# A change to a kernel

A Trainium2 kernel in raw Bass for eight cores. Each change is traced through the code before it is run; then its result is given, and at the end why.

## The inputs

From the reference program:

~~~python
D_MODEL = 1024
BATCH = 16
SEQ = 256
DEPTH = 1
DEC_BATCH = 8
DEC_SEQ = 1024
PAST_LEN = 512
GRID_W = 64
N_DIFF_HEADS = 6
DIFF_HEAD_DIM = 64
DIFF_V_DIM = 2 * DIFF_HEAD_DIM
N_FOURIER_HEADS = 4
FOURIER_HEAD_DIM = 64
D_FOURIER = N_FOURIER_HEADS * FOURIER_HEAD_DIM
D_ATTN = N_DIFF_HEADS * DIFF_V_DIM
D_MIX = D_FOURIER + D_ATTN
D_QK = N_DIFF_HEADS * 2 * DIFF_HEAD_DIM
D_IN = D_FOURIER + 2 * D_QK + D_ATTN
D_FF = 2816
CONV_W = 3
ROPE_THETA = 10000.0
EPS = 1e-6
Q_BLOCK = 128
def setup_inputs(seed: int = 0) -> dict:
    key = jax.random.key(seed)
    ks = jax.random.split(key, 26)
    f32 = jnp.float32
    def nrm(k, shape, s):
        return jax.random.normal(k, shape, f32) * s
    return {
        'x_prompt': nrm(ks[0], (BATCH, SEQ, D_MODEL), 1.0),
        'x_sample': nrm(ks[1], (DEC_BATCH, DEC_SEQ, D_MODEL), 1.0),
        'cache_k': nrm(ks[2], (DEC_BATCH, DEPTH, N_DIFF_HEADS, PAST_LEN, 2, DIFF_HEAD_DIM), 1.0),
        'cache_v': nrm(ks[3], (DEC_BATCH, DEPTH, N_DIFF_HEADS, PAST_LEN, DIFF_V_DIM), 1.0),
        'c': nrm(ks[4], (DEC_BATCH, D_MODEL), 1.0),
        'c_ctx': nrm(ks[5], (D_MODEL,), 1.0),
        'norm1_g': 1.0 + nrm(ks[6], (DEPTH, D_MODEL), 0.02),
        'norm2_g': 1.0 + nrm(ks[7], (DEPTH, D_MODEL), 0.02),
        'w_ada': nrm(ks[8], (DEPTH, D_MODEL, 6 * D_MODEL), 0.5 * D_MODEL ** -0.5),
        'b_ada': nrm(ks[9], (DEPTH, 6 * D_MODEL), 0.02),
        'w_in': nrm(ks[10], (DEPTH, D_MODEL, D_IN), D_MODEL ** -0.5),
        'q_norm_g': 1.0 + nrm(ks[11], (DEPTH, DIFF_HEAD_DIM), 0.02),
        'k_norm_g': 1.0 + nrm(ks[12], (DEPTH, DIFF_HEAD_DIM), 0.02),
        'lam_q1': nrm(ks[13], (DEPTH, DIFF_HEAD_DIM), 0.1),
        'lam_k1': nrm(ks[14], (DEPTH, DIFF_HEAD_DIM), 0.1),
        'lam_q2': nrm(ks[15], (DEPTH, DIFF_HEAD_DIM), 0.1),
        'lam_k2': nrm(ks[16], (DEPTH, DIFF_HEAD_DIM), 0.1),
        'subln_g': 1.0 + nrm(ks[17], (DEPTH, DIFF_V_DIM), 0.02),
        'w_out': nrm(ks[18], (DEPTH, D_MIX, D_MODEL), D_MIX ** -0.5),
        'w_gate': nrm(ks[19], (DEPTH, D_MODEL, D_FF), D_MODEL ** -0.5),
        'w_up': nrm(ks[20], (DEPTH, D_MODEL, D_FF), D_MODEL ** -0.5),
        'conv_w': nrm(ks[21], (DEPTH, CONV_W, D_FF), CONV_W ** -0.5),
        'conv_b': nrm(ks[22], (DEPTH, D_FF), 0.02),
        'w_down': nrm(ks[23], (DEPTH, D_FF, D_MODEL), D_FF ** -0.5),
    }
~~~

## The kernel

This version passes the check below. Parts that the changes do not touch are left out, as marked.

~~~python
import numpy as np
import ml_dtypes
import concourse.bass as bass
import concourse.mybir as mybir
from concourse.bass_utils import run_bass_kernel_spmd
from contextlib import ExitStack
F32 = mybir.dt.float32
BF16 = mybir.dt.bfloat16
AF = mybir.ActivationFunctionType
ALU = mybir.AluOpType
D = 1024
H = 6
DFF = 2816
NFC = DFF // 128
EPS = 1e-6
LAM_INIT = 0.8 - 0.6 * 1.0
NCORES = 8
NTOK = 1536
NV = 171
V_BADA, V_N1, V_N2, V_CS, V_CC, V_CW, V_CB, V_QG, V_KG, V_SG = 0, 48, 56, 64, 72, 80, 146, 168, 169, 170
def build_nc():
    nc = bass.Bass("TRN2", target_bir_lowering=False)
    def din(name, shape, dt=F32):
        return nc.dram_tensor(name, list(shape), dt, kind="ExternalInput").ap()
    def dout(name, shape, dt=F32):
        return nc.dram_tensor(name, list(shape), dt, kind="ExternalOutput").ap()
# ... lines 27 to 36 left out
    w_down = din("w_down", [8, 128, NFC, 128])
    c_bf = din("c_bf", [128, 4, 128], BF16)
    c_rope = din("c_rope", [128, 2, 1024])
    c_dftc = din("c_dftc", [128, 256], BF16)
    c_dfts = din("c_dfts", [128, 8, 2048], BF16)
    c_dftp = din("c_dftp", [128, 2, 512], BF16)
    yT = dout("yT", [128, 3, 8, 512])
    nkT = dout("nkT", [128, H, 512])
    nv = dout("nv", [2, H, 256, 128])
    es = ExitStack()
    with es:
        def sb(name, shape, dt=F32):
            return es.enter_context(nc.sbuf_tensor(name, list(shape), dt))
        def sem(name):
            return es.enter_context(nc.semaphore(name))
        ps_all = es.enter_context(nc.psum_tensor("ps_all", [128, 4096], F32))
        def bank(i, n=512, off=0):
            return ps_all[:, i * 512 + off: i * 512 + off + n]
        vec = sb("vec", [128, NV])
        cbf = sb("cbf", [128, 4, 128], BF16)
# ... lines 57 to 62 left out
        lamb = sb("lamb", [128, 256])
        epsc = sb("epsc", [128, 1])
        tmp16 = sb("tmp16", [128, 3, 16])
        dftc = sb("dftc", [128, 256], BF16)[:]
        dftp = sb("dftp", [128, 2, 512], BF16)[:]
        lamjunk = sb("lamjunk", [128, 128])
        R0 = 73728
        ARENA_BYTES = R0 + 129024
        arena = sb("arena", [128, ARENA_BYTES // 4])
        def carve(off, shape, dt=F32):
            n = 1
            for s_ in shape[1:]:
                n *= s_
            if dt == F32:
                assert off + 4 * n <= ARENA_BYTES
                ap = arena[:, off // 4: off // 4 + n]
            else:
                assert off + 2 * n <= ARENA_BYTES
                ap = arena[:, off // 4: off // 4 + n // 2].bitcast(BF16)
            if len(shape) == 3:
                ap = ap.rearrange("p (a b) -> p a b", a=shape[1])
            elif len(shape) == 4:
                ap = ap.rearrange("p (a b c) -> p a b c", a=shape[1], b=shape[2])
            return ap
        x = [carve(b * 16384, [128, 8, 512]) for b in range(3)]
        hT = carve(49152, [128, 8, NTOK], BF16)
        mixT = hT
# ... lines 90 to 94 left out
        V_own = carve(R0, [128, 12, 768], BF16)
        qT = carve(R0 + 18432, [128, 6, NTOK], BF16)
        kT_own = carve(R0 + 36864, [128, 6, NTOK], BF16)
        xfT = carve(R0 + 55296, [128, 2, NTOK], BF16)
        win_slots = [carve(R0 + 61440 + i * 8192, [128, 8, 512], BF16) for i in range(3)]
        sq_r = [carve(R0 + 86016 + i * 1024, [128, 512], BF16) for i in range(2)]
        qnb_r = [carve(R0 + 88064 + i * 1024, [128, 512], BF16) for i in range(2)]
# ... lines 102 to 107 left out
        kst_r = [carve(R0 + 118784 + i * 2048, [128, 512]) for i in range(2)]
        kT_cache = carve(R0 + 122880, [128, 6, 512], BF16)
        V_cache = carve(R0 + 61440, [128, 4, 768], BF16)
        dfts = carve(R0 + 67584, [128, 8, 2048], BF16)
        u_tok = carve(R0 + 100352, [128, 12, 512], BF16)
        E_r = [carve(R0 + 67584 + i * 2048, [128, 2, 512], BF16) for i in range(3)]
        o3 = R0 + 73728
        zcS = [carve(o3 + i * 2048, [128, 512]) for i in range(2)]; o3 += 4096
# ... lines 116 to 120 left out
        NPS = 3
# ... lines 122 to 130 left out
        NGU = 6
# ... lines 132 to 146 left out
        d_rope, d_dftc, d_dftp, d_dfts, d_vc, d_wout, d_ck = [
            sem("d_" + n) for n in ("rope", "dftc", "dftp", "dfts", "vc", "wout", "ck")]
# ... lines 149 to 166 left out
        pj_mm = sem("pj_mm")
        xf_cp = sem("xf_cp")
# ... lines 169 to 176 left out
        t2_ok = sem("t2_ok")
        qk_ok = sem("qk_ok")
        kc_ok = sem("kc_ok")
        v_mm = sem("v_mm")
# ... lines 181 to 184 left out
        fu_eva = sem("fu_eva")
        fu_evd = sem("fu_evd")
        f2_mm = sem("f2_mm")
        f2_eva = sem("f2_eva")
        f2_evd = sem("f2_evd")
        qk_mm = sem("qk_mm")
        e_ok = sem("e_ok")
        av_mm = sem("av_mm")
        ab_a = sem("ab_a")
# ... lines 194 to 222 left out
        units = []
# ... lines 224 to 227 left out
        NU = len(units)
        def q_unit(i):
            return units[i][1:] if 0 <= i < NU and units[i][0] == "q" else None
        def rope_no(u):
            return sum(1 for x_ in range(6, u) if order[x_][1] < 2)
        def rope_before(u):
            last = [x_ for x_ in range(6, u - 1) if order[x_][1] < 2 and x_ % 2 == u % 2]
            return rope_no(last[-1]) + 1 if last else 0
        def kp_no(u):
            return sum(1 for x_ in range(6, u) if order[x_][1] == 2 and order[x_][0] >= 8)
        def last_unit(g):
            return max(u for u in range(42) if order[u][0] // 4 == g)
# ... lines 240 to 242 left out
        for gi, (hh, q0, nq, p_) in enumerate(groups):
# ... lines 244 to 246 left out
        NA = len(aun)
# ... lines 248 to 274 left out
        def means_before(t, banks):
            done = [x[1] for u in range(max(0, t - 2)) for x in fin_at[u] if x[0] == "c1" and mean_bank[x[1]] in banks]
            return max(done) + 1 if done else 0
        def fin_bufs(g):
            if groups[g][2] == 256:
                s_ = g % NPS
                return zcP[0][s_], zcP[1][s_], ocP[0][s_], ocP[1][s_], ofP[s_], osqP[s_], olnP[s_]
            return zcS[0], zcS[1], ocS[0], ocS[1], ofS, osqS, olnS
        def oz_banks(g):
            if groups[g][2] == 256:
                bO, bZ = (4, 5) if g % 2 == 0 else (6, 7)
                return bank(bO, 256, 0), bank(bO, 256, 256), bank(bZ, 256, 0), bank(bZ, 256, 256)
            return bank(4), bank(5), bank(6), bank(7)
        def k_tile(g, ti):
            hh, q0, nq, p_ = groups[g]
            j = 8 + 2 * p_ + ti if nq == 256 else ti
            if nq == 512 and ti >= 8:
                return kT_cache[:, hh, (ti - 8) * 128:(ti - 7) * 128]
            return kT_own[:, hh, j * 128:(j + 1) * 128]
        def v_tile(g, ti):
            hh, q0, nq, p_ = groups[g]
            j = 8 + 2 * p_ + ti if nq == 256 else ti
            if nq == 512 and ti >= 8:
                return V_cache[:, ti - 8, hh * 128:(hh + 1) * 128]
            return V_own[:, j, hh * 128:(hh + 1) * 128]
        f2 = [(fc, [8 + 2 * p_, 9 + 2 * p_], dftp, 256, 1024 + 256 * p_, 0, 256) for p_ in range(2) for fc in range(2)] \
            + [(fc, list(range(8)), dfts, 1024, 0, c0, 512) for fc in range(2) for c0 in (0, 512)]
        def ffn_bank(f, i):
            return (6 * f + i) % 8
        def taps(ap, a, e):
            return ap[:, 1024:1536].rearrange("p (s t) -> p s t", s=2)[:, :, a:e]
        def pe_program(h):
            def ada_part(j, slots, landed, done, bk):
                for qq in range(4):
                    h.wait_ge(landed[qq], done)
                    for c2 in range(2):
                        c = 2 * qq + c2
                        for k in range(8):
                            ins = h.matmul(bank(bk, 2, 2 * c), slots[qq][:, k, c2 * 128:(c2 + 1) * 128], sT[:, k, :], start=(k == 0), stop=(k == 7))
                    ins.then_inc(ada_mm, 1)
            def sumsq1(b):
                h.wait_ge(sq1_ok, 2 * b + 2)
                for k in range(8):
                    ins = h.matmul(bank(b), ones_bf, sq1[:, k, :], start=(k == 0), stop=(k == 7))
                ins.then_inc(ss1_mm, 1)
            h.wait_ge(d_cbf, 16)
            h.wait_ge(s_pre, 3)
# ... lines 322 to 326 left out
            for t in range(NU + 4):
                d = q_unit(t - 4)
                if d and d[0] >= 2 and d[1] < 2:
# ... lines 330 to 332 left out
                    if w > 0:
                        h.wait_ge(t2_ok, w)
                    h.matmul(bank(5), perm, qnb_r[u % 2], start=True, stop=True).then_inc(rot_mm, 1)
                c_ = q_unit(t - 2)
                if c_ and c_[0] >= 2:
# ... lines 338 to 340 left out
                    if v >= 2:
                        h.wait_ge(ln_ok, v - 1)
                    h.matmul(bank(3 + u % 2), blk64, sq_r[u % 2], start=True, stop=True).then_inc(ms_mm, 1)
                if t >= NU:
                    continue
                step = units[t]
                if step[0] == "q":
# ... lines 348 to 354 left out
                    if 3 <= u < 9:
                        h.wait_ge(xf_cp, u - 2)
                    if u >= 9:
                        h.wait_ge(qn_ok, u - 8)
                    for k in range(8):
                        ins = h.matmul(bank(u % 3), win_slots[g % 3][:, k, mc * 128:(mc + 1) * 128], hT[:, k, b * 512:(b + 1) * 512],
                                       start=(k == 0), stop=(k == 7))
                    ins.then_inc(pj_mm, 1)
                else:
                    j = step[1]
# ... lines 365 to 368 left out
            for i in range(12):
# ... lines 370 to 379 left out
                for k in range(8):
                    ins = h.matmul(bank(B7), hT[:, k, i * 128:(i + 1) * 128], win_slots[1][:, k, :], start=(k == 0), stop=(k == 7))
                ins.then_inc(v_mm, 1)
            h.wait_ge(d_dftc, 16)
            h.wait_ge(xf_cp, 6)
            h.wait_ge(qn_ok, 36)
            for i in range(12):
                if i == 3:
                    h.wait_ge(v_eva, 12)
                    h.wait_ge(v_evd, 12)
                if i >= 4 and i % 2 == 0:
                    h.wait_ge(fu_eva, i // 2 - 1)
                if i >= 4 and i % 2 == 1:
                    h.wait_ge(fu_evd, i // 2 - 1)
                for fc in range(2):
                    ins = h.matmul(bank(i % 4, 256, fc * 256), xfT[:, fc, i * 128:(i + 1) * 128], dftc, start=True, stop=True)
                ins.then_inc(fu_mm, 1)
            h.wait_ge(fu_eva, 6)
            h.wait_ge(fu_evd, 6)
            h.wait_ge(d_dftp, 16)
            for n, (fc, tiles, table, ns, tok0, c0, ncol) in enumerate(f2):
                if n == 4:
                    h.wait_ge(d_dfts, 16)
                if n >= 4 and n % 2 == 0:
                    h.wait_ge(f2_evd, n // 2 - 1)
                if n >= 4 and n % 2 == 1:
                    h.wait_ge(f2_eva, n // 2 - 1)
                idx = 0
                for jl, j in enumerate(tiles):
                    for cs in range(2):
                        ins = h.matmul(bank(n % 4, ncol), u_tok[:, j, fc * 256 + cs * 128: fc * 256 + cs * 128 + 128],
                                       table[:, jl, cs * ns + c0: cs * ns + c0 + ncol], start=(idx == 0), stop=(idx == 2 * len(tiles) - 1))
                        idx += 1
                ins.then_inc(f2_mm, 1)
            def mean_of(g, u):
                nq = groups[g][2]
                h.wait_ge(f_sq, g + 1)
                if mean_bank[g] < 4:
                    h.wait_ge(e_ok, min(u + 2, NA))
                else:
                    h.wait_ge(ab_d, aun[u][0])
                    if g > 0:
                        h.wait_ge(f_ln, g)
                h.matmul(bank(mean_bank[g], nq), mean128, fin_bufs(g)[5], start=True, stop=True).then_inc(f_mm, 1)
            h.wait_ge(qk_ok, 24)
            h.wait_ge(kc_ok, 6)
            h.wait_ge(d_ck, 16)
            h.wait_ge(f2_eva, 4)
            h.wait_ge(f2_evd, 4)
            h.wait_ge(v_cast, 4)
            for t in range(NA + 2):
                if t < NA:
# ... lines 432 to 440 left out
                    h.matmul(bank(pr[0], nq), kt[0:64, :], qT[0:64, hh, q0:q0 + nq], start=True, stop=True)
                    h.matmul(bank(pr[1], nq), kt[64:128, :], qT[64:128, hh, q0:q0 + nq], start=True, stop=True).then_inc(qk_mm, 1)
                u = t - 2
                if u < 0:
# ... lines 445 to 460 left out
                E = E_r[u % 3]
# ... lines 462 to 478 left out
            def sumsq2(j):
                h.wait_ge(sq2_ok, j + 1)
                if j % 8 == 0 and j >= 16:
                    h.wait_ge(ln2_ok, j // 8 - 1)
                h.matmul(bank(4 + (j // 8) % 2), ones_bf, sq2[j % 3], start=(j % 8 == 0), stop=(j % 8 == 7)).then_inc(ss2_mm, 1)
# ... lines 484 to 513 left out
            def up_block(f, b):
                if f == 0:
                    h.wait_ge(ln2_ok, 2 if b < 2 else 3)
                elif b == 2:
                    h.wait_ge(uT_ok, 3 * (f - 1) + 1)
                for k in range(8):
                    ins = h.matmul(bank(ffn_bank(f, 3 + b)), wu_r[f % NGU][:, k, :], hT[:, k, b * 512:(b + 1) * 512], start=(k == 0), stop=(k == 7))
                ins.then_inc(u_mm, 1)
# ... lines 522 to 547 left out
        def down_bank(j):
            return (6 * NFC + j) % 8
        def act_program(h):
# ... lines 551 to 554 left out
            def rstd_of(b):
                h.wait_ge(ss1_mm, b + 1)
                h.activation(out=rstd1[b], in_=bank(b), func=AF.Ln, scale=1.0 / D, bias=epsc[:]).then_inc(ln1_ok, 1)
                h.wait_ge(ln1_ok, b + 1)
                h.activation(out=rstd1[b], in_=rstd1[b], func=AF.Exp, scale=-0.5).then_inc(rs1_ok, 1)
            def h_odd(b):
                cnd = 0 if b < 2 else 1
                h.wait_ge(xn_ok, b + 1)
                if b == 0:
                    h.wait_ge(s_G, 1)
                    h.wait_ge(ada_ev, 2)
                for k in range(5, 8):
                    h.activation(out=hT[:, k, b * 512:(b + 1) * 512], in_=xn[b][:, k, :], func=AF.Identity,
                                 scale=G1[:, k, cnd:cnd + 1], bias=mods[:, 0, k, cnd:cnd + 1]).then_inc(h_a, 1)
# ... lines 569 to 579 left out
            for t in range(NU + 4):
# ... lines 581 to 592 left out
                if s_:
                    m, b, u = s_
                    h.wait_ge(pj_mm, u + 1)
                    if m < 2:
                        h.activation(out=xfT[:, m, b * 512:(b + 1) * 512], in_=bank(u % 3), func=AF.Copy).then_inc(xf_cp, 1)
                    else:
                        v = u - 6
                        if v >= 2:
                            h.wait_ge(ms_mm, v - 1)
                        h.activation(out=sq_r[u % 2], in_=bank(u % 3), func=AF.Square).then_inc(sq_ok, 1)
                if c_ and c_[0] >= 2:
                    m, b, u = c_
                    if b < 2:
                        h.wait_ge(qn_ok, u - 5)
                        if rope_before(u) > 0:
                            h.wait_ge(rot_mm, rope_before(u))
                        h.activation(out=qnb_r[u % 2], in_=qn_r[u % 2], func=AF.Copy).then_inc(cast_ok, 1)
                    elif m >= 8:
                        h.wait_ge(qn_ok, u - 5)
                        h.activation(out=kT_own[:, m - 8, 1024:1536], in_=kst_r[(m - 8) % 2], func=AF.Copy).then_inc(kc_ok, 1)
            for i in range(12):
                B6 = 6 if i % 2 == 0 else 3
                h.wait_ge(v_mm, i + 1)
                if i < 8:
                    h.activation(out=V_own[:, i, 0:256], in_=bank(B6, 256), func=AF.Copy).then_inc(v_eva, 1)
                else:
                    if i >= 10:
                        h.wait_ge(v_cast, i - 9)
                        h.wait_ge(d_nv[i % 2], 16)
                    h.activation(out=vst_r[i % 2][:, 0:256], in_=bank(B6, 256), func=AF.Copy).then_inc(v_eva, 1)
            h.wait_ge(v_cast, 4)
            h.wait_ge(qk_ok, 24)
            for i in range(0, 12, 2):
                h.wait_ge(fu_mm, i + 1)
                h.activation(out=u_tok[:, i, :], in_=bank(i % 4), func=AF.Copy).then_inc(fu_eva, 1)
            for n, (fc, tiles, table, ns, tok0, c0, ncol) in enumerate(f2):
                if n % 2 == 1:
                    h.wait_ge(f2_mm, n + 1)
                    h.activation(out=mixT[:, fc, tok0 + c0: tok0 + c0 + ncol], in_=bank(n % 4, ncol), func=AF.Copy).then_inc(f2_eva, 1)
            def fin(what, g):
                nq = groups[g][2]
                Z0, Z1, O0, O1, OF, OSQ, OLN = fin_bufs(g)
                if what == "c1":
                    h.wait_ge(f_of, g + 1)
                    h.activation(out=OSQ, in_=OF, func=AF.Square).then_inc(f_sq, 1)
                else:
                    h.wait_ge(f_mm, g + 1)
                    h.activation(out=OLN, in_=bank(mean_bank[g], nq), func=AF.Ln, bias=epsc[:]).then_inc(f_ln, 1)
                    h.wait_ge(f_ln, g + 1)
                    h.activation(out=OLN, in_=OLN, func=AF.Exp, scale=-0.5).then_inc(f_rs, 1)
            for t in range(NA + 2):
                b_ = t - 1
                if 0 <= b_ < NA:
# ... lines 646 to 648 left out
                    E = E_r[b_ % 3]
# ... lines 650 to 660 left out
                if last:
                    Z0, Z1, O0, O1, OF, OSQ, OLN = fin_bufs(g)
                    bO0, bO1, bZ0, bZ1 = oz_banks(g)
                    h.wait_ge(av_mm, u + 1)
                    if nq == 256:
                        if g == 0:
                            h.wait_ge(f2_mm, 8)
                        if g >= NPS:
                            h.wait_ge(f_of, g - NPS + 1)
                        h.activation(out=Z0, in_=bZ0, func=AF.Ln).then_inc(fzl, 1)
# ... lines 671 to 675 left out
                    else:
                        if g >= 13:
                            h.wait_ge(f_of, g)
                        h.activation(out=Z1, in_=bZ1, func=AF.Ln).then_inc(fzl, 1)
                        h.activation(out=O0, in_=bO0, func=AF.Copy).then_inc(ab_a, 1)
                        h.wait_ge(fzl, g + 1)
                        h.activation(out=Z1, in_=Z1, func=AF.Exp, scale=-1.0).then_inc(fz, 1)
# ... lines 683 to 686 left out
            def norm2(b):
                cnd = 0 if b < 2 else 1
                h.wait_ge(ss2_mm, 8 * b + 8)
                if b == 2:
                    h.wait_ge(xn2_ok, 8)
                h.activation(out=rstd2[b % 2], in_=bank(4 + b % 2), func=AF.Ln, scale=1.0 / D, bias=epsc[:]).then_inc(ln2_ok, 1)
                h.wait_ge(ln2_ok, b + 1)
                h.activation(out=rstd2[b % 2], in_=rstd2[b % 2], func=AF.Exp, scale=-0.5).then_inc(rs2_ok, 1)
            def h2_odd(b, k):
                cnd = 0 if b < 2 else 1
                h.wait_ge(xn2_ok, 8 * b + k + 1)
                h.activation(out=hT[:, k, b * 512:(b + 1) * 512], in_=xn2[k % 2], func=AF.Identity,
                             scale=G2[:, k, cnd:cnd + 1], bias=mods[:, 3, k, cnd:cnd + 1]).then_inc(h2_a, 1)
# ... lines 700 to 725 left out
        def dve_program(h):
# ... lines 727 to 739 left out
            h.wait_ge(s_pre, 4)
            h.tensor_reduce(out=lam_t[:, 0:2], in_=lamjunk[:].rearrange("p (a b) -> p a b", a=2), axis=mybir.AxisListType.X, op=ALU.add).then_inc(s_pre, 1)
            h.wait_ge(s_cexp, 2)
            h.tensor_tensor(out=lam_t[:, 4:5], in0=lam_t[:, 2:3], in1=lam_t[:, 3:4], op=ALU.subtract).then_inc(s_pre, 1)
            h.wait_ge(s_pre, 6)
            h.tensor_scalar(out=lam_t[:, 5:6], in0=lam_t[:, 4:5], scalar1=LAM_INIT, scalar2=-1.0, op0=ALU.add, op1=ALU.mult).then_inc(s_pre, 1)
            h.tensor_scalar(out=lam_t[:, 6:7], in0=vec[:, V_SG:V_SG + 1], scalar1=1.0 - LAM_INIT, scalar2=None, op0=ALU.mult).then_inc(s_pre, 1)
            def ada_mods(g, j):
                h.wait_ge(ada_mm, 4 * g + 4)
                bk = (6, 7)[g] if g < 2 else 6 + j % 2
                h.tensor_tensor(out=mods[:, j, :, :], in0=bank(bk, 16).rearrange("p (c t) -> p c t", t=2),
                                in1=vec[:, V_BADA + j * 8:V_BADA + j * 8 + 8].unsqueeze(2).to_broadcast([128, 8, 2]), op=ALU.add).then_inc(ada_ev, 1)
            def scale_of(Gm, j, vcol, evicted):
                h.wait_ge(ada_ev, evicted)
                h.scalar_tensor_tensor(out=Gm[:], in0=mods[:, j, :, :], scalar=1.0, in1=vec[:, vcol:vcol + 8].unsqueeze(2).to_broadcast([128, 8, 2]),
                                       op0=ALU.add, op1=ALU.mult).then_inc(s_G, 1)
            def xn_of(b):
                h.wait_ge(rs1_ok, b + 1)
                h.tensor_tensor(out=xn[b], in0=x[b], in1=rstd1[b].unsqueeze(1).to_broadcast([128, 8, 512]), op=ALU.mult).then_inc(xn_ok, 1)
            def h_even(b):
                cnd = 0 if b < 2 else 1
                h.wait_ge(xn_ok, b + 1)
                for k in range(5):
                    h.tensor_scalar(out=hT[:, k, b * 512:(b + 1) * 512], in0=xn[b][:, k, :], scalar1=G1[:, k, cnd:cnd + 1],
                                    scalar2=mods[:, 0, k, cnd:cnd + 1], op0=ALU.mult, op1=ALU.add).then_inc(h_d, 1)
            xn_of(0)
            ada_mods(0, 1)
# ... lines 767 to 772 left out
            h_even(1)
            xn_of(2)
            h_even(2)
            h.wait_ge(d_rope, 16)
            for t in range(NU + 4):
                d = q_unit(t - 4)
                if d and d[0] >= 2 and d[1] < 2:
# ... lines 780 to 785 left out
                    h.wait_ge(t1_ok, w + 1)
                    h.tensor_tensor(out=qn_r[r], in0=bank(5), in1=sinT[:, b * 512:(b + 1) * 512], op=ALU.mult).then_inc(t2_ok, 1)
                    h.wait_ge(t2_ok, w + 1)
                    h.tensor_tensor(out=dst[:, hh, b * 512:(b + 1) * 512], in0=t1_r[r], in1=qn_r[r], op=ALU.add).then_inc(qk_ok, 1)
                c_ = q_unit(t - 2)
                if c_ and c_[0] >= 2:
# ... lines 792 to 802 left out
                    else:
                        w = rope_no(u)
                        if rope_before(u) > 0:
                            h.wait_ge(qk_ok, rope_before(u))
                        h.scalar_tensor_tensor(out=qn_r[r], in0=bank(u % 3), scalar=gcol, in1=ln_r[r], op0=ALU.mult, op1=ALU.mult).then_inc(qn_ok, 1)
                        h.wait_ge(qn_ok, u - 5)
                        h.tensor_tensor(out=t1_r[r], in0=qn_r[r], in1=cosT[:, b * 512:(b + 1) * 512], op=ALU.mult).then_inc(t1_ok, 1)
                if t < NU and units[t][0] == "ada":
                    ada_mods(units[t][1], units[t][1])
            for i in range(12):
                B7 = 7 if i % 2 == 0 else 4
                h.wait_ge(v_mm, i + 1)
                if i < 8:
                    h.tensor_copy(out=V_own[:, i, 256:768], in_=bank(B7)).then_inc(v_evd, 1)
# ... lines 817 to 822 left out
                    h.wait_ge(v_eva, i + 1)
                    h.tensor_copy(out=V_own[:, i, :], in_=vst).then_inc(v_cast, 1)
            scale_of(G2, 4, V_N2, 6)
            for i in range(1, 12, 2):
                h.wait_ge(fu_mm, i + 1)
                h.tensor_copy(out=u_tok[:, i, :], in_=bank(i % 4)).then_inc(fu_evd, 1)
            for n, (fc, tiles, table, ns, tok0, c0, ncol) in enumerate(f2):
                if n % 2 == 0:
                    h.wait_ge(f2_mm, n + 1)
                    h.tensor_copy(out=mixT[:, fc, tok0 + c0: tok0 + c0 + ncol], in_=bank(n % 4, ncol)).then_inc(f2_evd, 1)
            def fin2(g):
                hh, q0, nq, p_ = groups[g]
                OF, OSQ, OLN = fin_bufs(g)[4:]
                h.wait_ge(f_rs, g + 1)
                h.scalar_tensor_tensor(out=mixT[:, 2 + hh, q0:q0 + nq], in0=OF, scalar=sgs, in1=OLN, op0=ALU.mult, op1=ALU.mult).then_inc(f_ok, 1)
            def own(n):
                h.wait_ge(fo, n)
            n_fo = 0
            n_fz = 0
            for u in range(NA):
                g, ti, first, last = aun[u]
                nq = groups[g][2]
                if last:
# ... lines 846 to 855 left out
                    else:
# ... lines 857 to 868 left out
                        own(n_fo)
                    h.scalar_tensor_tensor(out=OF, in0=O1, scalar=neglam, in1=O0, op0=ALU.mult, op1=ALU.add).then_inc(f_of, 1)
                for what, g2 in fin_at[u]:
                    if what == "c2":
# ... lines 873 to 901 left out
            for f in range(NFC):
# ... lines 903 to 913 left out
                h.wait_ge(cv_ok, 4 * f + 2)
                h.scalar_tensor_tensor(out=taps(t1, 0, 255), in0=gp[:, :, 1:256], scalar=w2, in1=taps(t1, 0, 255), op0=ALU.mult, op1=ALU.add).then_inc(cv_ok, 1)
                h.wait_ge(si_ok, f + 1)
                for b in range(3):
                    h.wait_ge(u_mm, 3 * f + b + 1)
                    h.tensor_tensor(out=uT[:, f, b * 512:(b + 1) * 512], in0=t1[:, b * 512:(b + 1) * 512], in1=bank(ffn_bank(f, 3 + b)), op=ALU.mult).then_inc(uT_ok, 1)
            for j in range(24):
# ... lines 921 to 923 left out
                h.scalar_tensor_tensor(out=x[b][:, d_, :], in0=bank(down_bank(j)), scalar=mods[:, 5, d_, cnd:cnd + 1], in1=x[b][:, d_, :],
                                       op0=ALU.mult, op1=ALU.add).then_inc(y_ok, 1)
        def pool_program(h):
            def load_wa1(j):
                for qq in range(4):
                    if j == 2:
                        h.wait_ge(ada_mm, qq + 1)
                    else:
                        h.wait_ge(ada_mm, 4 * j - 4 + qq + 1)
                    h.dma_start(out=wa1[qq], in_=w_ada[4 * j + qq]).then_inc(d_wa1[qq], 16)
            def load_win(g):
                if g >= 3:
                    h.wait_ge(pj_mm, last_unit(g - 3) + 1)
                h.dma_start(out=win_slots[g % 3], in_=w_in[g]).then_inc(d_win[g % 3], 16)
            for qq in range(4):
# ... lines 939 to 951 left out
            h.dma_start(out=kT_cache, in_=ck).then_inc(d_ck, 16)
            h.wait_ge(v_mm, 12)
            h.dma_start(out=V_cache, in_=cv).then_inc(d_vc, 16)
            h.wait_ge(f2_mm, 8)
            h.wait_ge(d_nv[0], 32)
            h.wait_ge(d_nv[1], 32)
            h.wait_ge(v_cast, 4)
# ... lines 959 to 962 left out
            def load_gu(f):
                if f >= NGU:
                    h.wait_ge(u_mm, 3 * (f - NGU) + 3)
                h.dma_start(out=wg_r[f % NGU], in_=w_gate[f]).then_inc(d_gu[f % NGU], 16)
                h.dma_start(out=wu_r[f % NGU], in_=w_up[f]).then_inc(d_gu[f % NGU], 16)
# ... lines 968 to 981 left out
        def sp_program(h):
            h.dma_start(out=vec[:], in_=vecT).then_inc(d_vec, 16)
            h.dma_start(out=cbf[:], in_=c_bf).then_inc(d_cbf, 16)
            h.dma_start(out=lamb[:], in_=lamv.partition_broadcast(128)).then_inc(d_lamb, 16)
            h.dma_start(out=x[0], in_=xT[:, 0]).then_inc(d_x[0], 16)
# ... lines 987 to 990 left out
            h.wait_ge(h_a, 9)
            h.dma_start(out=ropeT, in_=c_rope).then_inc(d_rope, 16)
            h.dma_start(out=dftc, in_=c_dftc).then_inc(d_dftc, 16)
            h.dma_start(out=dftp, in_=c_dftp).then_inc(d_dftp, 16)
            for hh in range(H):
                h.wait_ge(qn_ok, kst_unit(hh) - 5)
                h.dma_start(out=nkT[:, hh, :], in_=kst_r[hh % 2]).then_inc(d_nk[hh % 2], 16)
            for ti in range(4):
                pi, tt = ti // 2, ti % 2
                h.wait_ge(v_eva, 9 + ti)
                h.wait_ge(v_evd, 9 + ti)
                h.dma_start(out=nv[pi, :, tt * 128:(tt + 1) * 128, :].rearrange("h s d -> s h d"),
                            in_=vst_r[ti % 2].rearrange("p (h d) -> p h d", d=128)).then_inc(d_nv[ti % 2], 16)
            h.wait_ge(v_mm, 12)
            h.wait_ge(qk_ok, 24)
            h.dma_start(out=dfts, in_=c_dfts).then_inc(d_dfts, 16)
            for j in range(24):
                d_, b = j // 3, j % 3
                h.wait_ge(y_ok, j + 1)
# ... lines 1010 to 1015 left out
        def kst_unit(hh):
            return order.index((8 + hh, 2))
# ... lines 1018 to 1023 left out
def _consts():
    bf = ml_dtypes.bfloat16
# ... lines 1026 to 1036 left out
    cbf = np.stack([blk, ones, mean, perm], 1).astype(bf)
# ... lines 1038 to 1041 left out
    half = d // 32
# ... lines 1043 to 1048 left out
    rope = np.stack([cosT, sinT], 1).astype(np.float32)
    dd = np.arange(64)
    a = 2 * np.pi * np.outer(dd, dd) / 64
    C = np.zeros((128, 128)); Sn = np.zeros((128, 128))
    for hh in range(2):
        C[hh * 64:(hh + 1) * 64, hh * 64:(hh + 1) * 64] = np.cos(a)
        Sn[hh * 64:(hh + 1) * 64, hh * 64:(hh + 1) * 64] = np.sin(a)
    dftc = np.concatenate([C, Sn], 1).astype(bf)
    def posdft(n):
        tt = np.arange(n)
        aa = 2 * np.pi * ((np.outer(tt, tt)) % n) / n
        sc = 1.0 / np.sqrt(n * 64.0)
        m = np.concatenate([np.cos(aa) * sc, -np.sin(aa) * sc], 1)
        return m.reshape(n // 128, 128, 2 * n).transpose(1, 0, 2).astype(bf)
    return dict(c_bf=cbf, c_rope=rope, c_dftc=dftc, c_dfts=posdft(1024), c_dftp=posdft(256))
_CACHE = {}
def _in_maps(inp):
    f = lambda a: np.ascontiguousarray(np.asarray(a, dtype=np.float32))
    cs = _consts()
    shared = dict(cs)
    def chunks(w, cols):
        w = np.asarray(w, np.float32)
        return np.ascontiguousarray(w.reshape(w.shape[0] // 128, 128, w.shape[1] // cols, cols).transpose(2, 1, 0, 3))
    shared["w_ada"] = chunks(inp["w_ada"][0], 256)
    shared["w_in"] = chunks(inp["w_in"][0], 512)
    shared["w_out"] = chunks(inp["w_out"][0], D)[0]
    shared["w_gate"] = chunks(inp["w_gate"][0], 128)
    shared["w_up"] = chunks(inp["w_up"][0], 128)
    shared["w_down"] = chunks(inp["w_down"][0], 128)
    shared["lamv"] = f(np.concatenate([inp["lam_q1"][0], inp["lam_k1"][0], inp["lam_q2"][0], inp["lam_k2"][0]])).reshape(1, 256)
    def col(v, n):
        return np.asarray(v, np.float32).reshape(n, 128).T
    maps = []
    for i in range(NCORES):
        vt = np.zeros((128, NV), np.float32)
        vt[:, V_BADA:V_BADA + 48] = col(inp["b_ada"][0], 48)
        vt[:, V_N1:V_N1 + 8] = col(inp["norm1_g"][0], 8)
        vt[:, V_N2:V_N2 + 8] = col(inp["norm2_g"][0], 8)
        vt[:, V_CS:V_CS + 8] = col(inp["c"][i], 8)
        vt[:, V_CC:V_CC + 8] = col(inp["c_ctx"], 8)
        vt[:, V_CW:V_CW + 66] = col(np.asarray(inp["conv_w"][0]).reshape(-1), 66)
        vt[:, V_CB:V_CB + 22] = col(inp["conv_b"][0], 22)
        vt[:, V_QG] = np.tile(np.asarray(inp["q_norm_g"][0], np.float32), 2)
        vt[:, V_KG] = np.tile(np.asarray(inp["k_norm_g"][0], np.float32), 2)
        vt[:, V_SG] = np.asarray(inp["subln_g"][0], np.float32)
        m = dict(shared)
        m["vecT"] = vt
        x = np.concatenate([inp["x_sample"][i], inp["x_prompt"][2 * i], inp["x_prompt"][2 * i + 1]], 0)
        m["xT"] = f(np.asarray(x).reshape(3, 512, 8, 128).transpose(3, 0, 2, 1))
        m["ck"] = f(np.asarray(inp["cache_k"][i, 0]).reshape(H, 512, 128).transpose(2, 0, 1))
        m["cv"] = f(np.asarray(inp["cache_v"][i, 0]).reshape(H, 4, 128, 128).transpose(2, 1, 0, 3).reshape(128, 4, 768))
        maps.append(m)
    return maps
# ... lines 1102 to 1115 left out
~~~

## The check

Each version is built for the chip and then run in the instruction-level simulator with its race detector on. The run must end, and the outputs must be finite and agree with the reference within bounds. A version can fail by a data race, a semaphore race, a deadlock, NaN or inf, wrong values, a read of memory that it has not written, or a refusal by the build. The simulator fills memory that was never written with NaN and refuses most reads of bytes that still belong to an earlier tile.

## Change 1, to the kernel above

~~~diff
--- before.py
+++ after.py
@@ -37,8 +37,8 @@
     w_down = din("w_down", [8, 128, NFC, 128])
     c_bf = din("c_bf", [128, 4, 128], BF16)
     c_rope = din("c_rope", [128, 2, 1024])
-    c_dftc = din("c_dftc", [128, 256], BF16)
-    c_dfts = din("c_dfts", [128, 8, 2048], BF16)
+    c_dftc = din("c_dftc", [128, 770], BF16)
+    c_dfts = din("c_dfts", [128, 4, 1024], BF16)
     c_dftp = din("c_dftp", [128, 2, 512], BF16)
     yT = dout("yT", [128, 3, 8, 512])
     nkT = dout("nkT", [128, H, 512])
@@ -63,7 +63,9 @@
         lamb = sb("lamb", [128, 256])
         epsc = sb("epsc", [128, 1])
         tmp16 = sb("tmp16", [128, 3, 16])
-        dftc = sb("dftc", [128, 256], BF16)[:]
+        dftc = sb("dftc", [128, 770], BF16)[:]
+        xh = sb("xh", [128, 2], BF16)[:]
+        uh = sb("uh", [1, 256], BF16)[:]
         dftp = sb("dftp", [128, 2, 512], BF16)[:]
         lamjunk = sb("lamjunk", [128, 128])
         R0 = 73728
@@ -95,7 +97,9 @@
         V_own = carve(R0, [128, 12, 768], BF16)
         qT = carve(R0 + 18432, [128, 6, NTOK], BF16)
         kT_own = carve(R0 + 36864, [128, 6, NTOK], BF16)
-        xfT = carve(R0 + 55296, [128, 2, NTOK], BF16)
+        eo = carve(R0 + 55296, [128, 2, 2, 512], BF16)
+        xp = carve(R0 + 59392, [128, 2, 512], BF16)
+        xf32 = carve(R0 + 36864, [128, 2, 1024])
         win_slots = [carve(R0 + 61440 + i * 8192, [128, 8, 512], BF16) for i in range(3)]
         sq_r = [carve(R0 + 86016 + i * 1024, [128, 512], BF16) for i in range(2)]
         qnb_r = [carve(R0 + 88064 + i * 1024, [128, 512], BF16) for i in range(2)]
@@ -108,8 +112,9 @@
         kst_r = [carve(R0 + 118784 + i * 2048, [128, 512]) for i in range(2)]
         kT_cache = carve(R0 + 122880, [128, 6, 512], BF16)
         V_cache = carve(R0 + 61440, [128, 4, 768], BF16)
-        dfts = carve(R0 + 67584, [128, 8, 2048], BF16)
-        u_tok = carve(R0 + 100352, [128, 12, 512], BF16)
+        dfts = carve(R0 + 77824, [128, 4, 1024], BF16)
+        u_tok = carve(R0 + 100352, [128, 8, 512], BF16)
+        bS = [carve(R0 + 108544 + i * 2048, [128, 512]) for i in range(2)]
         E_r = [carve(R0 + 67584 + i * 2048, [128, 2, 512], BF16) for i in range(3)]
         o3 = R0 + 73728
         zcS = [carve(o3 + i * 2048, [128, 512]) for i in range(2)]; o3 += 4096
@@ -187,6 +192,13 @@
         f2_mm = sem("f2_mm")
         f2_eva = sem("f2_eva")
         f2_evd = sem("f2_evd")
+        eo_ok = sem("eo_ok")
+        uh_mm = sem("uh_mm")
+        uh_ok = sem("uh_ok")
+        fs_mm = sem("fs_mm")
+        fs_b = sem("fs_b")
+        fs_t = sem("fs_t")
+        fs_ok = sem("fs_ok")
         qk_mm = sem("qk_mm")
         e_ok = sem("e_ok")
         av_mm = sem("av_mm")
@@ -297,8 +309,7 @@
             if nq == 512 and ti >= 8:
                 return V_cache[:, ti - 8, hh * 128:(hh + 1) * 128]
             return V_own[:, j, hh * 128:(hh + 1) * 128]
-        f2 = [(fc, [8 + 2 * p_, 9 + 2 * p_], dftp, 256, 1024 + 256 * p_, 0, 256) for p_ in range(2) for fc in range(2)] \
-            + [(fc, list(range(8)), dfts, 1024, 0, c0, 512) for fc in range(2) for c0 in (0, 512)]
+        f2 = [(fc, p_) for p_ in range(2) for fc in range(2)]
         def ffn_bank(f, i):
             return (6 * f + i) % 8
         def taps(ap, a, e):
@@ -382,8 +393,13 @@
                 ins.then_inc(v_mm, 1)
             h.wait_ge(d_dftc, 16)
             h.wait_ge(xf_cp, 6)
+            h.wait_ge(eo_ok, 7)
             h.wait_ge(qn_ok, 36)
-            for i in range(12):
+            h.wait_ge(t2_ok, 24)
+            for fc in range(2):
+                ins = h.matmul(ps_all[0:1, 5 * 512 + fc * 128:5 * 512 + fc * 128 + 128], xh[:, fc:fc + 1], dftc[:, 0:128], start=True, stop=True)
+            ins.then_inc(uh_mm, 1)
+            for i in range(8):
                 if i == 3:
                     h.wait_ge(v_eva, 12)
                     h.wait_ge(v_evd, 12)
@@ -392,24 +408,31 @@
                 if i >= 4 and i % 2 == 1:
                     h.wait_ge(fu_evd, i // 2 - 1)
                 for fc in range(2):
-                    ins = h.matmul(bank(i % 4, 256, fc * 256), xfT[:, fc, i * 128:(i + 1) * 128], dftc, start=True, stop=True)
+                    if i < 4:
+                        for cs in range(2):
+                            ins = h.matmul(bank(i % 4, 128, fc * 256 + cs * 128), eo[:, fc, cs, i * 128:(i + 1) * 128], dftc[:, cs * 128:(cs + 1) * 128], start=True, stop=True)
+                    else:
+                        ins = h.matmul(bank(i % 4, 256, fc * 256), xp[:, fc, (i - 4) * 128:(i - 3) * 128], dftc[:, 0:256], start=True, stop=True)
                 ins.then_inc(fu_mm, 1)
-            h.wait_ge(fu_eva, 6)
-            h.wait_ge(fu_evd, 6)
+            h.wait_ge(fu_eva, 4)
+            h.wait_ge(fu_evd, 4)
+            h.wait_ge(uh_ok, 1)
+            h.wait_ge(d_dfts, 16)
+            for fc in range(2):
+                for i in range(4):
+                    h.matmul(bank(4 + fc), u_tok[:, i, fc * 256:fc * 256 + 128], dfts[:, i, 0:512], start=(i == 0), stop=False)
+                h.matmul(bank(4 + fc), uh[0:1, fc * 128:fc * 128 + 128], dftc[0:1, 256:768], start=False, stop=True)
+                for i in range(4):
+                    h.matmul(bank(6 + fc, 511, 1), u_tok[:, i, fc * 256 + 128:fc * 256 + 256], dfts[:, i, 513:1024], start=(i == 0), stop=(i == 3))
+                for i in range(4):
+                    h.matmul(bank(6 + fc, 1, 0), u_tok[:, i, fc * 256:fc * 256 + 128], dftc[:, 768:769], start=False, stop=False, skip_group_check=True)
+                h.matmul(bank(6 + fc, 1, 0), uh[0:1, fc * 128:fc * 128 + 128], dftc[0:1, 256:257], start=False, stop=True, skip_group_check=True).then_inc(fs_mm, 1)
             h.wait_ge(d_dftp, 16)
-            for n, (fc, tiles, table, ns, tok0, c0, ncol) in enumerate(f2):
-                if n == 4:
-                    h.wait_ge(d_dfts, 16)
-                if n >= 4 and n % 2 == 0:
-                    h.wait_ge(f2_evd, n // 2 - 1)
-                if n >= 4 and n % 2 == 1:
-                    h.wait_ge(f2_eva, n // 2 - 1)
-                idx = 0
-                for jl, j in enumerate(tiles):
+            for n, (fc, p_) in enumerate(f2):
+                for jl in range(2):
                     for cs in range(2):
-                        ins = h.matmul(bank(n % 4, ncol), u_tok[:, j, fc * 256 + cs * 128: fc * 256 + cs * 128 + 128],
-                                       table[:, jl, cs * ns + c0: cs * ns + c0 + ncol], start=(idx == 0), stop=(idx == 2 * len(tiles) - 1))
-                        idx += 1
+                        ins = h.matmul(bank(n % 4, 256), u_tok[:, 4 + 2 * p_ + jl, fc * 256 + cs * 128: fc * 256 + cs * 128 + 128],
+                                       dftp[:, jl, cs * 256: cs * 256 + 256], start=(jl == 0 and cs == 0), stop=(jl == 1 and cs == 1))
                 ins.then_inc(f2_mm, 1)
             def mean_of(g, u):
                 nq = groups[g][2]
@@ -424,8 +447,10 @@
             h.wait_ge(qk_ok, 24)
             h.wait_ge(kc_ok, 6)
             h.wait_ge(d_ck, 16)
-            h.wait_ge(f2_eva, 4)
-            h.wait_ge(f2_evd, 4)
+            h.wait_ge(f2_eva, 2)
+            h.wait_ge(f2_evd, 2)
+            h.wait_ge(fs_t, 2)
+            h.wait_ge(fs_ok, 6)
             h.wait_ge(v_cast, 4)
             for t in range(NA + 2):
                 if t < NA:
@@ -594,7 +619,8 @@
                     m, b, u = s_
                     h.wait_ge(pj_mm, u + 1)
                     if m < 2:
-                        h.activation(out=xfT[:, m, b * 512:(b + 1) * 512], in_=bank(u % 3), func=AF.Copy).then_inc(xf_cp, 1)
+                        xdst = xp[:, m, :] if b == 2 else xf32[:, m, b * 512:(b + 1) * 512]
+                        h.activation(out=xdst, in_=bank(u % 3), func=AF.Copy).then_inc(xf_cp, 1)
                     else:
                         v = u - 6
                         if v >= 2:
@@ -622,13 +648,19 @@
                     h.activation(out=vst_r[i % 2][:, 0:256], in_=bank(B6, 256), func=AF.Copy).then_inc(v_eva, 1)
             h.wait_ge(v_cast, 4)
             h.wait_ge(qk_ok, 24)
-            for i in range(0, 12, 2):
+            h.wait_ge(uh_mm, 1)
+            h.activation(out=uh, in_=ps_all[0:1, 5 * 512:5 * 512 + 256], func=AF.Copy).then_inc(uh_ok, 1)
+            for i in range(0, 8, 2):
                 h.wait_ge(fu_mm, i + 1)
                 h.activation(out=u_tok[:, i, :], in_=bank(i % 4), func=AF.Copy).then_inc(fu_eva, 1)
-            for n, (fc, tiles, table, ns, tok0, c0, ncol) in enumerate(f2):
+            for fc in range(2):
+                h.wait_ge(fs_mm, fc + 1)
+                h.activation(out=bS[fc], in_=bank(6 + fc), func=AF.Copy).then_inc(fs_b, 1)
+                h.activation(out=mixT[:, fc, 512:513], in_=bank(6 + fc, 1), func=AF.Copy).then_inc(fs_t, 1)
+            for n, (fc, p_) in enumerate(f2):
                 if n % 2 == 1:
                     h.wait_ge(f2_mm, n + 1)
-                    h.activation(out=mixT[:, fc, tok0 + c0: tok0 + c0 + ncol], in_=bank(n % 4, ncol), func=AF.Copy).then_inc(f2_eva, 1)
+                    h.activation(out=mixT[:, fc, 1024 + 256 * p_:1280 + 256 * p_], in_=bank(n % 4, 256), func=AF.Copy).then_inc(f2_eva, 1)
             def fin(what, g):
                 nq = groups[g][2]
                 Z0, Z1, O0, O1, OF, OSQ, OLN = fin_bufs(g)
@@ -664,7 +696,7 @@
                     h.wait_ge(av_mm, u + 1)
                     if nq == 256:
                         if g == 0:
-                            h.wait_ge(f2_mm, 8)
+                            h.wait_ge(f2_mm, 4)
                         if g >= NPS:
                             h.wait_ge(f_of, g - NPS + 1)
                         h.activation(out=Z0, in_=bZ0, func=AF.Ln).then_inc(fzl, 1)
@@ -773,6 +805,14 @@
             h_even(1)
             xn_of(2)
             h_even(2)
+            def fold():
+                h.wait_ge(xf_cp, 4)
+                h.tensor_copy(out=xh.unsqueeze(2), in_=xf32[:, :, 512:513]).then_inc(eo_ok, 1)
+                for cs in range(2):
+                    h.tensor_copy(out=eo[:, :, cs, 0:1], in_=xf32[:, :, 0:1]).then_inc(eo_ok, 1)
+                for fc in range(2):
+                    h.tensor_tensor(out=eo[:, fc, 0, 1:512], in0=xf32[:, fc, 1:512], in1=xf32[:, fc, 1023:512:-1], op=ALU.add).then_inc(eo_ok, 1)
+                    h.tensor_tensor(out=eo[:, fc, 1, 1:512], in0=xf32[:, fc, 1:512], in1=xf32[:, fc, 1023:512:-1], op=ALU.subtract).then_inc(eo_ok, 1)
             h.wait_ge(d_rope, 16)
             for t in range(NU + 4):
                 d = q_unit(t - 4)
@@ -807,6 +847,8 @@
                         h.scalar_tensor_tensor(out=qn_r[r], in0=bank(u % 3), scalar=gcol, in1=ln_r[r], op0=ALU.mult, op1=ALU.mult).then_inc(qn_ok, 1)
                         h.wait_ge(qn_ok, u - 5)
                         h.tensor_tensor(out=t1_r[r], in0=qn_r[r], in1=cosT[:, b * 512:(b + 1) * 512], op=ALU.mult).then_inc(t1_ok, 1)
+                if t < NU and units[t][0] == "ada" and units[t][1] == 2:
+                    fold()
                 if t < NU and units[t][0] == "ada":
                     ada_mods(units[t][1], units[t][1])
             for i in range(12):
@@ -823,13 +865,18 @@
                     h.wait_ge(v_eva, i + 1)
                     h.tensor_copy(out=V_own[:, i, :], in_=vst).then_inc(v_cast, 1)
             scale_of(G2, 4, V_N2, 6)
-            for i in range(1, 12, 2):
+            for i in range(1, 8, 2):
                 h.wait_ge(fu_mm, i + 1)
                 h.tensor_copy(out=u_tok[:, i, :], in_=bank(i % 4)).then_inc(fu_evd, 1)
-            for n, (fc, tiles, table, ns, tok0, c0, ncol) in enumerate(f2):
+            for fc in range(2):
+                h.wait_ge(fs_b, fc + 1)
+                h.tensor_copy(out=mixT[:, fc, 0:1], in_=bank(4 + fc, 1)).then_inc(fs_ok, 1)
+                h.tensor_tensor(out=mixT[:, fc, 1:512], in0=bank(4 + fc, 511, 1), in1=bS[fc][:, 1:512], op=ALU.add).then_inc(fs_ok, 1)
+                h.tensor_tensor(out=mixT[:, fc, 1023:512:-1], in0=bank(4 + fc, 511, 1), in1=bS[fc][:, 1:512], op=ALU.subtract).then_inc(fs_ok, 1)
+            for n, (fc, p_) in enumerate(f2):
                 if n % 2 == 0:
                     h.wait_ge(f2_mm, n + 1)
-                    h.tensor_copy(out=mixT[:, fc, tok0 + c0: tok0 + c0 + ncol], in_=bank(n % 4, ncol)).then_inc(f2_evd, 1)
+                    h.tensor_copy(out=mixT[:, fc, 1024 + 256 * p_:1280 + 256 * p_], in_=bank(n % 4, 256)).then_inc(f2_evd, 1)
             def fin2(g):
                 hh, q0, nq, p_ = groups[g]
                 OF, OSQ, OLN = fin_bufs(g)[4:]
@@ -952,7 +999,7 @@
             h.dma_start(out=kT_cache, in_=ck).then_inc(d_ck, 16)
             h.wait_ge(v_mm, 12)
             h.dma_start(out=V_cache, in_=cv).then_inc(d_vc, 16)
-            h.wait_ge(f2_mm, 8)
+            h.wait_ge(f2_mm, 4)
             h.wait_ge(d_nv[0], 32)
             h.wait_ge(d_nv[1], 32)
             h.wait_ge(v_cast, 4)
@@ -995,15 +1042,14 @@
             for hh in range(H):
                 h.wait_ge(qn_ok, kst_unit(hh) - 5)
                 h.dma_start(out=nkT[:, hh, :], in_=kst_r[hh % 2]).then_inc(d_nk[hh % 2], 16)
+            h.wait_ge(pj_mm, last_unit(2) + 1)
+            h.dma_start(out=dfts, in_=c_dfts).then_inc(d_dfts, 16)
             for ti in range(4):
                 pi, tt = ti // 2, ti % 2
                 h.wait_ge(v_eva, 9 + ti)
                 h.wait_ge(v_evd, 9 + ti)
                 h.dma_start(out=nv[pi, :, tt * 128:(tt + 1) * 128, :].rearrange("h s d -> s h d"),
                             in_=vst_r[ti % 2].rearrange("p (h d) -> p h d", d=128)).then_inc(d_nv[ti % 2], 16)
-            h.wait_ge(v_mm, 12)
-            h.wait_ge(qk_ok, 24)
-            h.dma_start(out=dfts, in_=c_dfts).then_inc(d_dfts, 16)
             for j in range(24):
                 d_, b = j // 3, j % 3
                 h.wait_ge(y_ok, j + 1)
@@ -1053,14 +1099,20 @@
     for hh in range(2):
         C[hh * 64:(hh + 1) * 64, hh * 64:(hh + 1) * 64] = np.cos(a)
         Sn[hh * 64:(hh + 1) * 64, hh * 64:(hh + 1) * 64] = np.sin(a)
-    dftc = np.concatenate([C, Sn], 1).astype(bf)
+    alt = np.where(np.arange(512) % 2 == 0, 1.0, -1.0) / 256.0
+    rows = np.concatenate([np.tile(alt, (128, 1)), alt[:128, None], np.zeros((128, 1))], 1)
+    dftc = np.concatenate([C, Sn, rows], 1).astype(bf)
+    tt = np.arange(512)
+    aa = 2 * np.pi * (np.outer(tt, tt) % 1024) / 1024
+    half = np.concatenate([np.cos(aa), -np.sin(aa)], 1) / 256.0
+    dfts = half.reshape(4, 128, 1024).transpose(1, 0, 2).astype(bf)
     def posdft(n):
         tt = np.arange(n)
         aa = 2 * np.pi * ((np.outer(tt, tt)) % n) / n
         sc = 1.0 / np.sqrt(n * 64.0)
         m = np.concatenate([np.cos(aa) * sc, -np.sin(aa) * sc], 1)
         return m.reshape(n // 128, 128, 2 * n).transpose(1, 0, 2).astype(bf)
-    return dict(c_bf=cbf, c_rope=rope, c_dftc=dftc, c_dfts=posdft(1024), c_dftp=posdft(256))
+    return dict(c_bf=cbf, c_rope=rope, c_dftc=dftc, c_dfts=dfts, c_dftp=posdft(256))
 _CACHE = {}
 def _in_maps(inp):
     f = lambda a: np.ascontiguousarray(np.asarray(a, dtype=np.float32))
~~~

### Trace

1. The diff, in order.
   - Inputs: `c_dftc` becomes [128,770] and `c_dfts` becomes [128,4,1024].
   - SBUF: `dftc` grows, and `xh` and `uh` are new.
   - Arena: `xfT` is replaced by `eo`, `xp` and `xf32`. `dfts` moves to R0+77824, `u_tok` shrinks to 8 tiles, and `bS` is new at R0+108544.
   - Seven new semaphores; `f2` becomes four prompt pairs.
   - PE: `uh` matmuls into bank 5, eight `u_tok` tiles in banks 0–3, sample outputs in banks 4–7, prompt outputs in banks 0–3, new waits before attention.
   - ACT: `xf32`/`xp` copies, `uh`, `bS`, column 512; `f2_mm` 8 becomes 4.
   - DVE: `fold()`, `u_tok` odd tiles, the add and subtract into `mixT`.
   - Pool: the `f2_mm` wait goes from 8 to 4.
   - SP: the `dfts` load moves earlier. Host: new tables.

2. Space. The arena is 202752 bytes. Printed tensors: `vec` 684, `cbf` 1024, `lamb` 1024, `epsc` 4, `tmp16` 192, `dftc` 1540, `xh` 4, `uh` 512, `dftp` 2048, `lamjunk` 512, together 7544, giving 210296. The Trainium skill's SBUF page leaves about 208 KiB, 212992. The remaining bytes, about 2,500, must hold the tensors in unprinted lines 57–62. The names used from there (`mods`, `G1`, `G2`, `lam_t`, `sT`) are a few hundred bytes. No overflow shows.

3. Arithmetic. For t=1..511 `eo` holds x[t]±x[1024−t]: `1023:512:-1` gives 511 elements, matching `1:512`. Element 0 is x[0] in both halves, where the sine is 0. x[512] goes through `xh` and `uh` against `alt`, (−1)^n/256, and 1/sqrt(1024·64)=1/256. `dfts[:, i, 513:1024]` is −sin for n=1..511. Output n is A+B and output 1024−n is A−B. Column 512 needs (−1)^t over each 128-row tile, `dftc[:, 768:769]`, plus `uh` times `alt[0]`. The values agree with the DFT. The reversed slices are step −1 operands; nothing printed rejects them.

4. Does column 0 of bank 6+fc accumulate onto stale data? The first matmul on columns 1..511 has `start=True`, which clears the bits of the whole bank. Column 0 is not written there, so its first `start=False` matmul overwrites and the next four add. It closes.

5. PSUM reuse. Bank 5 was last read by rope on DVE: `wait_ge(t2_ok, 24)` (12 heads, two blocks) precedes `uh`. ACT reads it before `uh_ok` 1, and PE waits for that before bank 5 is written again. Banks 3, 4, 6 and 7 from the V stage close at i=3 with `v_eva` 12 and `v_evd` 12. Tiles i=4..7 wait for 1,1,2,2, the releases of banks 0–3. Prompt outputs wait `fu_eva` 4 and `fu_evd` 4. Attention waits `f2_eva` 2, `f2_evd` 2, `fs_t` 2 and `fs_ok` 6, equal to the increments issued.

6. `fold()` increments `eo_ok` 1+2+4=7, matching PE's wait. It waits `xf_cp` 4 and reads only `xf32`, blocks 0 and 1. That suffices if the first four units are those blocks; `order` is not printed, nor is the place of ada unit 2. `xf32` occupies 36864–45056, inside `kT_own`. DVE's rope writes come behind its own `wait_ge(t2_ok, w + 1)`, which covers `fold()` if fold comes first, and ACT's `kc_ok` copies wait on `qn_ok` from that queue. What lies there earlier is not printed. The deciding lines are left out here.

7. `dfts` is 8192 bytes at 77824–86016, exactly `win_slots[2]`. The five weight groups use slots 0,1,2,0,1, so slot 2 is last read by group 2. SP waits `pj_mm >= last_unit(2) + 1`. PE waits `d_dfts` 16 before the first read. This closes, and no cycle appears: SP waits only on earlier PE and DVE work.

8. `bS` is two 2048-byte tiles at 108544–112640, the old `u_tok` tiles 8–11. ACT writes each after `fs_mm`; DVE reads it after `fs_b` in the add and the subtract, which increment `fs_ok`. Who writes those bytes next, and after which wait?

9. Pool loads the output projection weights after `f2_mm` 4, `d_nv` 32 twice and `v_cast` 4. The destination line is left out, but printed facts bound it. `w_out` is 8 chunks of 1024 columns, 16384 bytes in bf16.
   - The `d_nv` waits point to bytes of `vst_r`. ACT overwrites `u_tok` (old 100352–112640) after `v_cast` without waiting for the nv stores that read `vst_r`, so `vst_r` lies outside it. Its two 3072-byte tiles fit exactly in 112640–118784, below `kst_r`.
   - The load runs beside attention, so it must end by `kT_cache` at 122880.
   - A 16384-byte run ending after 112640 and by 122880 starts no later than 106496, so it contains 108544–112640, all of `bS`. The old `f2_mm` 8 fits that: it released `u_tok`.

10. Does `f2_mm` 4 still release those bytes? Old readers were PE matmuls only, so the last matmul's increment sufficed. The new reader of `bS` is DVE. PE issues `fs_mm` 2, then waits only `d_dftp` 16, long since met, and runs sixteen 256-column matmuls. None waits `fs_b` or `fs_ok`; those PE waits come after the last `f2_mm` increment. At `f2_mm` 4, ACT may still be writing `bS[1]` and DVE still has up to two reads per fc.

11. Do the other Pool waits order it? `d_nv` and `v_cast` belong to the V stage, before `bS` is written. Lines 959–962 are unchanged and cannot name `fs_b`, `fs_t` or `fs_ok`. An unchanged `f2_evd` wait of 4 could never be met now. So on the printed lines the load and the `bS` accesses stay unordered.

12. Weighing. Banks, counts, table algebra and the `dfts` slot hold. The fault met first is the Pool weight load against ACT's writes and DVE's reads of `bS`: the `f2_mm` threshold was rescaled, while the last user of the region changed from PE to DVE. The overlap rests on an inferred address; the missing order is in print. The race detector is expected to report it; values might survive by timing.

Verdict before the run: it fails with a data race (chance of passing: 22 in 100).

### Result

The version failed with a data race.

~~~text
RaceCondition: Single-core race (core 0)
WRITE(arena) without proper synchronization with prior op READ(arena) which is DVE instruction #173, but this WRITE is only synchronized with DVE instructions through #170. The current op is SDMA packets on SWDGE queue 0 (qPoolDynamic) engines 0,1,2,3,4,5,6,7,8,9,10,11,12,13,14,15 (#31 on engine 0).
Prior Instruction I-7161 : DVE TensorTensor out=[dt.bfloat16@arena_set+25599:[[101376, 128], [-1, 511]]] in=[dt.float32@ps_all_set+2049:[[4096, 128], [1, 511]], dt.float32@arena_set+45569:[[50688, 128], [1, 511]]] op=AluOpType.subtract  update:S[fs_ok]++1
Current Instruction I-192 :  PL DMACopy out=[dt.bfloat16@arena_set+89088:[[101376, 128], [1, 8192]]] in=[dt.float32@w_out_set:[[8192, 128], [1, 8192]]] queue=qPoolDynamic mode=Copy oob_is_err=True cce_op=AluOpType.bypass single_packet=False ant_dge_precooked=False  update:S[d_wout]+=16
~~~

## Trying a fix

Steps 8 to 12 found it. The Pool write at bf16 element 89088 covers R0+104448 to R0+120832; DVE #173, the fc=0 subtract, reads `bS[0]` at float 45569, R0+108548. Pool is ordered only through DVE #170. It needs `fs_ok` 6, which also covers ACT's writes.

~~~diff
--- before.py
+++ after.py
@@ -1001,4 +1001,5 @@
             h.dma_start(out=V_cache, in_=cv).then_inc(d_vc, 16)
             h.wait_ge(f2_mm, 4)
+            h.wait_ge(fs_ok, 6)
             h.wait_ge(d_nv[0], 32)
             h.wait_ge(d_nv[1], 32)
~~~

DVE issues three `fs_ok` increments per `fc`, six in all, and each `bS` read follows `fs_b`, so the wait orders both the reads and ACT's writes before the load. No DVE or ACT work before `fs_ok` 6 depends on this load, so no cycle appears. PE's attention already waits for the same count. The remaining risk is a hidden later fault in left-out lines or a value bound missed through the bf16 fold. Chance of passing: 88 in 100.

The patched version passed the check.

The run confirms that the missing order was the fault in this check, and it shows no second one; the patched version was not run on a chip. The patch cures the fault: `h.wait_ge(fs_ok, 6)` counts all six DVE increments. It gives up the freedom for this load to overlap the last accesses of `bS`. `h.wait_ge(f2_mm, 4)` must stay, since it covers PE's reads of `u_tok`. No printed place shows another slip.

## Why change 1 failed

The rule comes from the code: a DMA's overwrite must be ordered after the completion of every earlier engine access of the bytes it covers, whichever engine makes that access. In the kernel before the change, `f2_mm` 8 met it, because the last readers of `u_tok` there were PE matmuls. A chip can be harmed: the Trainium skill's architecture page calls unsynchronised access to shared memory a real hazard. How often it would strike on a chip was not measured.

The trace in hindsight. Steps 8 to 11 decided it. Step 9 bounded the weight address by inference, since the destination line is left out; the message settles it inside that bound, containing all of `bS`.

Step 7 is false in "SP waits only on earlier PE and DVE work": `h.wait_ge(h_a, 9)` waits on ACT. No cycle follows from it. Step 10 is false in "those PE waits come after": PE never waits on `fs_b`; after the last `f2_mm` it waits on `fs_t` 2 and `fs_ok` 6. Step 11 overstates in placing `d_nv` before `bS` is written: nothing printed orders the last nv stores' completion before ACT's writes. Those stores do not wait on `bS` either, so its conclusion stands.

The doubts of steps 2 and 6, space and the order of units, rested on left-out lines; the patched version's pass settles them for this check.

To carry over. When a reused region gains a reader on another engine, check that its next overwrite is ordered after that reader's completion, by a direct wait or through a chain of waits; rescaling the old engine's count does not by itself give that order.
